# A change to a kernel

A Trainium2 kernel in raw Bass. Each change is traced through the code before it is run; then its result is given, and at the end why.

## The inputs

From the reference program:

~~~python
D_MODEL = 1024
BATCH = 1
SEQ = 256
DEPTH = 1
D_MIX = D_MODEL
RWKV_WIDTH = D_MIX // 2
RWKV_HEAD_DIM = 64
RWKV_HEADS = RWKV_WIDTH // RWKV_HEAD_DIM
DECAY_LORA = 64
ICLR_LORA = 64
GATE_LORA = 128
GLA_V_WIDTH = D_MIX - RWKV_WIDTH
GLA_HEADS = 4
GLA_DV = GLA_V_WIDTH // GLA_HEADS
GLA_DK = GLA_DV // 2
GLA_K_WIDTH = GLA_HEADS * GLA_DK
GLA_GATE_LORA = 16
GLA_TAU = 16.0
GLA_CHUNK = 16
N_GROUPS = 4
EXPERTS_PER_GROUP = 8
N_EXPERTS = N_GROUPS * EXPERTS_PER_GROUP
TOP_K = 2
D_EXPERT = 512
MOE_BLOCK = 128
RMS_EPS = 1e-6
RWKV_GN_EPS = 64e-5
RWKV_SPLITS = (RWKV_WIDTH, RWKV_WIDTH, RWKV_WIDTH, DECAY_LORA, DECAY_LORA, ICLR_LORA, ICLR_LORA, GATE_LORA)
GLA_SPLITS = (GLA_K_WIDTH, GLA_K_WIDTH, GLA_V_WIDTH, GLA_GATE_LORA, GLA_GATE_LORA, GLA_V_WIDTH)
RWKV_COLS = sum(RWKV_SPLITS)
D_IN_PROJ = RWKV_COLS + sum(GLA_SPLITS)
DEPTH_2 = 2
GRID_W = 64
CTX_LEN = 256
HEAD_DIM = 64
A_HEADS = 8
A_KV_HEADS = 2
A_GROUP = A_HEADS // A_KV_HEADS
B_HEADS = 4
C_GROUPS = 4
def setup_inputs(seed=0):
    out = dict(first_inputs(seed))
    for name, value in second_inputs(seed + 1).items():
        if name != "x":
            out[name + "_2"] = value
    return out
def setup_inputs(seed=0):
    import zlib
    import numpy as np
    out = dict(_drawn_inputs(seed))
    spreads = {}
    factors = {'rw_w2_f': 2.878,
     'rw_w2_b': 5.372,
     'rw_a0_b': 3.223,
     'rw_k_k': 2.775,
     'rw_ln_b': 8.0,
     'moe_b_coarse': 5.755,
     'moe_b_fine': 4.007,
     'norm_g_2': 2.901,
     'qk_g_2': 8.0,
     'diff_lam_2': 5.869,
     'diff_subln_g_2': 6.459}
    for name, (base, spread) in spreads.items():
        noise = np.random.default_rng([zlib.crc32(name.encode()), seed]).standard_normal(out[name].shape)
        drawn = base * np.exp(spread * noise) if base else spread * noise
        out[name] = jnp.asarray(drawn.astype(out[name].dtype))
    for name, factor in factors.items():
        out[name] = (out[name] * factor).astype(out[name].dtype)
    return out
~~~

## The kernel

This version passes the check below. Parts that the changes do not touch are left out, as marked.

~~~python
from contextlib import ExitStack
import math
import numpy as np
import concourse.bass as bass
from concourse import mybir
F32 = mybir.dt.float32
F32R = mybir.dt.float32r
BF16 = mybir.dt.bfloat16
U16 = mybir.dt.uint16
I32 = mybir.dt.int32
ACT = mybir.ActivationFunctionType
ALU = mybir.AluOpType
# ... lines 13 to 15 left out
KT = D // P
TX = 256
T2 = 2 * TX
# ... lines 19 to 22 left out
EPG = 8
NE = NG * EPG
DE = 512
DFF = 2816
NMOD = 9
RMS_EPS = 1e-6
GN_EPS = 64e-5
KAPPA = math.exp(-0.5)
TAU = 16.0
SLAB = 2048
NSLOT = 9
RCOL = 64
NXTRA = 1
FB = 256
FT = FB // P
S_WIN = 0
N_WIN = 14
# ... lines 40 to 47 stand in the diff
NOVF = (2 * TX - 1) // (CAP + 1)
NB = NE + NOVF
PERIOD = 8
OV_AT = (1, 4, 7)
MAIN_AT = (0, 2, 3, 5, 6)
NPER = NOVF // len(OV_AT)
GB = 8
NGR = -(-NB // GB)
E_SLABS = 6
N_EXP = NE * E_SLABS
B_FFN = DFF // FB
N_MOE = NB * E_SLABS
S_LAYER = S_MOE + N_MOE
SKEW = N_MOE % (NSLOT + NXTRA)
CTX_FIRST = 5
L_FFN0 = 0
L_WIN = 3 * B_FFN
# ... lines 65 to 72 left out
    return 2 + 5 * (n - 4) if n >= 4 else 0
def merge_half(h):
    return L_MERGE + 4 * h + (h > 1)
V_BRANCH = [merge_half(h) + 3 for h in range(6)]
VIRTUAL = sorted(V_BRANCH + [V_SRC, V_OUT, V_OUT + 1])
DRAM_LAYER = S_MOE + N_EXP
D_MERGE = L_MERGE
D_WOUT = D_MERGE + 18
D_FFN1 = D_WOUT + 4
D_LAYER = D_FFN1 + 3 * B_FFN
N_DRAM = DRAM_LAYER + 2 * D_LAYER
N_ATT = 33
SMALL = [("ln1", 8), ("mu", 15), ("w0", 8), ("a0", 8), ("kk", 4), ("ka", 4), ("rk", 4), ("lnw", 4),
         ("lnb", 4), ("gb", 4), ("gn", 4), ("ln2", 8), ("lnf", 8), ("rb", 36), ("ng", 48), ("qkg", 8),
         ("sub", 2), ("lam", 8), ("bada", 144), ("c", 16), ("eps", 3),
         ("erow", 31), ("eblk", 62)]
MIXP = [("router", 288), ("w2", 512), ("a2", 512), ("g2", 512), ("gw2", 256)]
# ... lines 90 to 99 stand in the diff
        out[name] = (at, n)
        at += n
    return out, at
def build(nc, slabs, xT, ctxT, small, mixp, attc, keepc, maskc, out):
    SM, NSM = places(SMALL)
    MP, NMP = places(MIXP)
    CA, NCA = places(ATTC)
    CK, NCK = places(KEEPC)
    CM, NCM = places(MASKC)
    ctx = ExitStack()
    with ctx:
        def sb(name, n):
            return ctx.enter_context(nc.sbuf_tensor(name, [P, n], F32))
        ring_at = -(-nc.sbuf_base // 32) * 32
        ring = sb("ring", NSLOT * SLAB)
        keep = sb("keep", NCK)
        par = sb("par", NSM)
# ... lines 117 to 124 left out
        rs = sb("rs", T2)
        RSR = rs[:, 0:RCOL]
        YVR, GSR = rs[0:32, 0:RCOL], rs[0:16, RCOL:2 * RCOL]
        tiny = sb("tiny", 100)
        wk_at = -(-nc.sbuf_base // 32) * 32
        wk = sb("wk", 18464)
# ... lines 131 to 156 left out
        bank = [ctx.enter_context(nc.psum_tensor(f"bank{i}", [P, 512], F32)) for i in range(8)]
# ... lines 158 to 166 left out
        AC = v3(ac_, 0, KT, T2)
        MOD = v4(mods, 0, 2, 72, 2)
        IDENT = keep[:, CK["ident"][0]:CK["ident"][0] + P]
        O1024 = keep[:, CK["o1024"][0]:CK["o1024"][0] + P]
# ... lines 171 to 173 left out
        def pc(name, i=0, n=1):
            o = SM[name][0] + i
            return par[:, o:o + n]
# ... lines 177 to 194 left out
        W_KDS = W_Y + 1024
        KDS = v3(wk, W_KDS, 4, TX)
        W_TAIL = W_KDS + 1024
        W1 = wk[:, W_TAIL:W_TAIL + 512]
        SA = wk[:, W_TAIL + 512:W_TAIL + 1024]
        ST = v3(wk, W_TAIL + 1024, 4, HD)
        BTK = wk[:, W_TAIL + 1280:W_TAIL + 1792]
        KHK = wk[:, W_TAIL + 1792:W_TAIL + 2304]
# ... lines 203 to 228 left out
        VG = v3(wk, W_TAIL, 2, 512)
        KGT = v4(wk, W_TAIL + 1024, 2, 2, P)
        STG = v4(wk, W_TAIL + 1536, 2, 2, P)
# ... lines 232 to 241 left out
        COMB = v3(rs, 0, 2, NE)
# ... lines 243 to 257 left out
        PB = v3(rs, 64, 2, GB * NGR)
        RH = v4(rs, 160, 2, GB * NGR, 2)
        OVE = rs[:, 352:352 + NOVF].bitcast(I32)
        OVN = rs[:, 368:369].bitcast(I32)
# ... lines 262 to 301 left out
        ACR = v3(over("acr", ac_at, 0, KT * T2), 0, KT, T2)
        PR = [[ac_[:, 1024 * q + 512 * m:1024 * q + 512 * m + 512] for m in range(2)] for q in range(2)]
        PTR = [[v3(ac_, 2048 + 1024 * q + 512 * m, 4, P) for m in range(2)] for q in range(2)]
        GS = [QK[:, 4, :], wk[:, 15360:15872]]
        GTMP = [wk[:, 8704:9216], wk[:, 17920:18432]]
        ca = {n: cst[:, o:o + k] for n, (o, k) in CA.items()}
        CS = ca["cs"].rearrange("p (a b) -> p a b", a=2)
        AMOD = v3(tiny, 16, 8, 2)
        GMOD = v3(tiny, 32, 8, 2)
        NM = tiny[:, 48:52]
        RSUM = tiny[:, 52:56]
        RREC = tiny[:, 56:60]
        LAMV = tiny[:, 60:64]
        LAME = tiny[:, 64:66]
        NLAM = tiny[:, 66:67]
        SUBS = tiny[:, 68:69]
        SEL32 = tiny[:, 16:48]
# ... lines 319 to 325 stand in the diff
            return sems[name]
        for name in (
            "consts xin ctxin attin sq ss sd hs hn xr slab_used proj projc shifted lin lora sig vtr vtrc cpre exps "
            "prep kk kks kk2 kkq kkd ktr ktrc mat matc w1 w1c sa sac yb ybc stp stc "
            "gu_ gu2 gln gpre gexp gprep gtr gtrc gmat gmatc gst gstc go goc ym ymc ysq yv yvd ybon ybc2 yg gsq gss "
            "gssd gsil mixr wo silc adm adr adt modc lam lamd lame lg rout2 gg uu sl fm fh av dd ad whi wlo hh hl "
            "qp qs qss qsd qn qr qd vt vtc f1 f1c f2 f2c sc nmx ex pn tr trc pv pvc ysq2 yss ysd ybd gp pj gsg gt wo2 "
            "xj dve_step act_step outd selb ones io tk tkh tkl ovf mo csz sel32").split():
            sems[name] = ctx.enter_context(nc.semaphore("s_" + name))
        for g in range(2):
            for name in ("ao", "x1", "x1c", "tb", "tu"):
                sems[f"{name}{g}"] = ctx.enter_context(nc.semaphore(f"s_{name}{g}"))
        reused = {"csq": ("w1", 4), "css": ("ktr", 2), "csd": ("ktrc", 2), "chs": ("w1c", 4), "chn": ("sa", 4),
                  "chh": ("sac", 4), "chl": ("yb", 4), "cgg": ("ybc", 4), "cuu": ("lora", 4), "csl": ("sig", 2),
                  "cfm": ("cpre", 2), "cfh": ("exps", 2), "cav": ("prep", 2), "cdd": ("stp", 2), "cad": ("stc", 2), "rx": ("kk", 1), "rxe": ("kks", 1), "posd": ("kkq", 1),
                  "s4": ("ao0", 24), "st": ("ao1", 24), "gi": ("x10", 28), "xe": ("x11", 28), "tki": ("tb0", 24),
                  "tke": ("tb1", 24), "gd": ("tu0", 28), "ge": ("tu1", 28), "pr": ("x1c0", 24), "yd": ("x1c1", 24),
# ... lines 343 to 352 left out
        def slot(n):
            if n < S_MOE:
                return n % NSLOT, n // NSLOT
            if n < S_LAYER:
                s, turn = (n - S_MOE) % (NSLOT + NXTRA), (n - S_MOE) // (NSLOT + NXTRA)
                return s, turn + (S_MOE // NSLOT if s < NSLOT else 0)
            s = (n - S_LAYER + SKEW) % NSLOT
            before = [m for m in range(S_LAYER, n) if (m - n) % NSLOT == 0 and (m - S_LAYER) % N_LAYER not in VIRTUAL]
            return s, S_MOE // NSLOT + N_MOE // (NSLOT + NXTRA) + (s < SKEW) + len(before)
        def slab(n):
            s = slot(n)[0]
            return ring[:, s * SLAB:(s + 1) * SLAB] if s < NSLOT else xtra
# ... lines 365 to 371 left out
        def slab_wait(eng, n, i=None, turns=0):
            s, turn = slot(n)
            value = 16 * (turn + 1)
            eng.wait_ge(ld[s], value if i is None else i * (16 * turns) + value)
# ... lines 376 to 479 left out
        def _(sp):
            sp.dma_start(xt_[:, :].rearrange("p (k t) -> p k t", k=KT)[:, :, 0:TX], xT).then_inc(sem("xin"), 16)
            for n in range(NSLOT):
                if n == 2:
                    sp.wait_ge(sem("consts"), 64)
                sp.dma_start(slab(n), slabs[n]).then_inc(ld[n], 16)
            with sp.Fori(0, S_MOE // NSLOT - 1) as i:
                for j in range(NSLOT):
                    sp.wait_ge(sem("slab_used"), i * NSLOT + (j + 1))
                    sp.dma_start(slab(j), slabs[bass.ds(i * NSLOT + (NSLOT + j), 1)].rearrange("a p n -> (a p) n")
                                 ).then_inc(ld[j], 16)
            def slot_free(n):
                k = n - S_MOE
# ... lines 493 to 498 left out
            def expert_load(b, n, j):
                slot_free(n)
                e, over_ = block_of(b)
                if not over_:
                    sp.dma_start(slab(n), slabs[S_MOE + E_SLABS * e + j]).then_inc(ld[slot(n)[0]], 16)
                else:
                    src = slabs[bass.ds(over_e[e] * E_SLABS + (S_MOE + j), 1)].rearrange("a p n -> (a p) n")
                    sp.dma_start(slab(n), src, cond=over_n > e).then_inc(ld[slot(n)[0]], 16)
# ... lines 507 to 515 left out
            for b in range(NB + 1):
# ... lines 517 to 519 left out
                if b < NB:
# ... lines 521 to 523 left out
                    for j in range(4):
                        if j == 2 and b in UNIT_AT:
                            unit_load(UNIT_AT[b])
                        expert_load(b, S_MOE + gu_slab(b, j), j)
                if b:
                    for j in range(2):
                        expert_load(b - 1, S_MOE + dn_slab(b - 1, j), 4 + j)
            at = DRAM_LAYER
            for n in range(S_LAYER, NSLABS):
# ... lines 533 to 535 left out
                sp.dma_start(slab(n), slabs[at]).then_inc(ld[slot(n)[0]], 16)
# ... lines 537 to 542 left out
        def _(pool):
# ... lines 544 to 548 left out
            for n in range(N_SPL):
                slab_wait(pool, S_WIN + n)
                pool.wait_ge(sem("whi"), n + 1)
                pool.tensor_tensor(wlo_of(S_WIN + n), slab(S_WIN + n), ww[n % 3][:, :].bitcast(F32), ALU.subtract
# ... lines 553 to 602 left out
            for l in range(2):
                for i in range(13):
# ... lines 605 to 607 left out
                    slab_wait(pool, n)
                    pool.wait_ge(sem("aw"), count("aw", N_ATT * l + i + 1))
                    pool.tensor_tensor(wlo_of(n), slab(n), att_whi(l, i).bitcast(F32), ALU.subtract
# ... lines 611 to 615 left out
        def _(pe):
            owed = [0]
            def used(n):
                owed[0] += n
            def group(o, pairs, signal=None, ready=None):
                last = None
                for k, (a, b) in enumerate(pairs):
                    if ready is not None:
                        name, base = ready
                        if k * KT % len(pairs) == 0:
                            pe.wait_ge(sem(name), base + k * KT // len(pairs) + 1)
                    last = pe.matmul(o, a, b, start=k == 0, stop=k == len(pairs) - 1)
                    if k == 0 and owed[0] and len(pairs) > 1:
                        last.then_inc(sem("slab_used"), owed[0])
                        owed[0] = 0
                if signal is not None:
                    last.then_inc(sem(signal), 1)
# ... lines 633 to 639 stand in the diff
                tiles = (3, 4, 0, 5, 6, 7) if n == 4 else (0, 6, 7)
                for j in tiles:
                    if j:
                        pe.wait_ge(sem("sq"), KT * n + j + 1)
                    else:
                        pe.wait_ge(sem("sacc"), count("sacc", added(n)))
                    for c in range(rows):
                        mm = pe.matmul(bank[3][0:rows, 0:RCOL], pc("erow", 15 - c, rows), HT[:, j, c * RCOL:(c + 1) * RCOL],
                                       start=j == tiles[0] and c == 0, stop=j == 7 and c == rows - 1)
                        if owed[0]:
                            mm.then_inc(sem("slab_used"), owed[0])
                            owed[0] = 0
                mm.then_inc(sem("ss"), 1)
                pe.wait_ge(sem("rrow"), count("rrow", n - 3))
                for c in range(rows):
                    mm = pe.matmul(bank[4][:, c * RCOL:(c + 1) * RCOL], IDENT[0:rows, c:c + 1].to_broadcast([rows, P]),
                                   RSR[0:rows, :], start=c == 0, stop=c == rows - 1)
                mm.then_inc(sem("rsb"), 1)
            def w8(n, half):
                s = slab(n).rearrange("p (k c) -> p k c", k=KT)
                return [s[:, k, half * P:(half + 1) * P] for k in range(KT)]
            ada_n = [0]
            def ada_t(g):
                pe.wait_ge(sem("adr"), g + 1)
                for h in range(2):
                    t = pe.matmul(bank[6 + g % 2][:, 256 + 32 * h:288 + 32 * h],
                                  SROW[:, h * P:(h + 1) * P], SEL32, start=True, stop=True)
                t.then_inc(sem("adt"), 1)
            def ada(k):
                for _ in range(k):
                    n = ada_n[0]
                    g, i = divmod(n, ADA_G)
# ... lines 672 to 682 stand in the diff
                                       start=i == 0 and k < 4, stop=last and k >= 4)
                        if k == 0 and owed[0]:
                            mm.then_inc(sem("slab_used"), owed[0])
                            owed[0] = 0
                    if last:
                        mm.then_inc(sem("adm"), 1)
# ... lines 689 to 696 stand in the diff
            def lora(d, b0):
                lo = 64 * d
                for kind, (wname, tile) in enumerate((("w2", 12), ("a2", 13))):
                    for j in range(4):
                        mm = pe.matmul(b3(b0 + 2 * kind + j // 2, 2)[:, j % 2, :],
                                       mp(wname)[lo:lo + 64, j * P:(j + 1) * P],
                                       p_tile(tile)[lo:lo + 64, :], start=True, stop=True)
                    mm.then_inc(sem("lora"), 1)
            for n in range(N_WIN):
                if n < N_SPL:
                    pe.wait_ge(sem("wlo"), n + 1)
                else:
                    slab_wait(pe, S_WIN + n)
                wait_at(pe, sem("projc"), n - 3)
                hi = ww[n % 3][:, :].rearrange("p (k c) -> p k c", k=KT)
                lo = wlo_of(S_WIN + n).rearrange("p (k c) -> p k c", k=KT)
                for half in range(2):
# ... lines 714 to 747 left out
            for d in range(2):
                if d:
                    pe.wait_ge(sem("ybc"), 2)
                    lora(1, 0)
                    ada(ADA_PREP)
# ... lines 753 to 760 left out
                for step in range(2):
# ... lines 762 to 774 left out
                    ada(ADA_MAT)
# ... lines 776 to 778 left out
                    for lv in range(7):
# ... lines 780 to 809 left out
                        if lv:
                            ada(1)
# ... lines 812 to 864 left out
            ada(ADA_GLA)
# ... lines 866 to 888 left out
            ada(ADA_GMAT)
# ... lines 890 to 908 left out
            mm.then_inc(sem("ym"), 1)
            pe.wait_ge(sem("ysq"), 1)
            for r in range(16):
                mm = pe.matmul(bank[2][0:32, 0:RCOL], pc("eblk", 30 - 2 * r, 32),
                               SQM[:, r // 4, r % 4 * RCOL:(r % 4 + 1) * RCOL], start=r == 0, stop=r == 15)
            mm.then_inc(sem("yv"), 1)
            pe.wait_ge(sem("ybon"), 1)
            for j in range(4):
                mm = pe.matmul(b3(j // 2, 2)[:, j % 2, :], BO64, TB[:, j, :], start=True, stop=True)
            mm.then_inc(sem("ybc2"), 1)
            for j in range(4):
                mm = pe.matmul(b3(4 + j // 2, 2)[:, j % 2, :], mp("g2")[:, j * P:(j + 1) * P], p_tile(14),
                               start=True, stop=True)
            mm.then_inc(sem("yg"), 1)
            pe.wait_ge(sem("yvr"), count("yvr", 1))
            for r in range(32):
                part, c = slice(r % 2 * 64, r % 2 * 64 + 64), r // 2 % 8 * RCOL
# ... lines 926 to 931 stand in the diff
                               SQM[:, r // 4, r % 4 * RCOL:(r % 4 + 1) * RCOL], start=r == 0, stop=r == 15)
            mm.then_inc(sem("gss"), 1)
            pe.wait_ge(sem("yvc"), count("yvc", 1))
            pe.wait_ge(sem("gsr"), count("gsr", 1))
            for r in range(16):
# ... lines 937 to 943 stand in the diff
                for half in range(2):
# ... lines 945 to 956 stand in the diff
                        mm = pe.transpose(bank[4 + 2 * tt + half][:, k * P:(k + 1) * P],
                                          H1[:, 4 * half + k, tt * P:(tt + 1) * P], IDENT)
                    mm.then_inc(sem("tk"), 1)
            pe.wait_ge(sem("selb"), 1)
            pe.wait_ge(sem("io"), 1)
            incl = MASK4[:, 0, P:2 * P]
            pe.matmul(bank[2][:, 0:NE], incl, SELB[:, 0, :], start=True, stop=True)
            pe.matmul(bank[2][:, NE:2 * NE], ONEB, SELB[:, 0, :], start=True, stop=False)
            pe.matmul(bank[2][:, NE:2 * NE], incl, SELB[:, 1, :], start=False, stop=True)
            pe.matmul(bank[2][:, 2 * NE:3 * NE], ONEB, SELB[:, 0, :], start=True, stop=False)
            pe.matmul(bank[2][:, 2 * NE:3 * NE], ONEB, SELB[:, 1, :], start=False, stop=True).then_inc(sem("posd"), 1)
            def put(o, a, b, start, stop, signal=None):
                mm = pe.matmul(o, a, b, start=start, stop=stop)
                if signal is not None:
                    mm.then_inc(sem(signal), 1)
                elif owed[0]:
                    mm.then_inc(sem("slab_used"), owed[0])
# ... lines 974 to 1004 left out
            def ctx_sums():
                for j in range(KT):
                    pe.wait_ge(sem("csq"), count("csq", j + 1))
                    put(bank[1][:, 0:TX], O1024, CHT[:, j, :], j == 0, j == KT - 1, "css" if j == KT - 1 else None)
# ... lines 1009 to 1032 left out
            def gate_up(b):
                for j in range(4):
                    n = S_MOE + gu_slab(b, j)
                    if b == 0:
                        pe.wait_ge(sem("xe"), count("xe", j + 1))
                    slab_wait(pe, n)
                    w = slab(n).rearrange("p (k f c) -> p k f c", k=2, f=NST)
# ... lines 1040 to 1046 left out
            def down_rows(b):
                pe.wait_ge(sem("pr"), count("pr", b + 1))
                for j in range(2):
                    n = S_MOE + dn_slab(b, j)
                    slab_wait(pe, n)
                    w = slab(n).rearrange("p (k f c) -> p k f c", k=2, f=NST)
# ... lines 1053 to 1437 left out
        def _(act):
# ... lines 1439 to 1443 left out
            def split_slab(ph, rel, i=None):
                n, un = ph["s0"] + rel, ph["unroll"]
                slab_wait(act, n, i, 3 * un // NSLOT)
                if i is not None or rel >= 3 or ph["norm"] == 7:
                    wait_at(act, sem("slab_used"), n - 2, i, 3 * un)
                act.activation(whi_of(rel), slab(n), ACT.Copy).then_inc(sem("whi"), 1)
            def split_att(l, i):
                n = att_slab(l, i)
                slab_wait(act, n)
                act.activation(att_whi(l, i), slab(n), ACT.Copy).then_inc(sem("aw"), 1)
# ... lines 1454 to 1456 left out
            def branch_high(l, br, k, tq):
                hi, _, full = branch_src(l, br)
                act.activation(hi[:, k, 0:tq], full[:, k, 0:tq], ACT.Copy).then_inc(sem("bh"), 1)
            def merged(l, j, tq):
                act.activation(merged_high(l, j)[:, 0:tq], AC[:, j, 0:tq], ACT.Copy).then_inc(sem("oh"), 1)
            def norm(n, T, ph=None, high=None):
                if ph is not None:
                    split_slab(ph, 0)
                    split_slab(ph, 1)
                sq = AC if n <= 3 else HT
                if n == 0:
                    act.wait_ge(sem("xin"), 16)
                elif n <= 3:
                    act.wait_ge(sem("xr"), n)
                for j in range(KT):
                    if n >= 4:
                        act.wait_ge(sem("xj"), 8 * (n - 4) + j + 1)
# ... lines 1474 to 1480 stand in the diff
                if n >= 3:
                    l, k = (n - 3) // 3, (n - 3) % 3
                    if ph is not None:
                        for j in range(KT):
                            act.wait_ge(sem("hs"), 8 * (n - 3) + j + 1)
                            for half in range(T // TX):
                                c = slice(half * TX, (half + 1) * TX)
                                ins = act.activation(high[j][:, c], HT[:, j, c], ACT.Identity,
                                                     bias=MOD[:, l, 24 * k + j, half:half + 1])
                            ins.then_inc(sem("hh"), 1)
                        return
                    for j in range(KT + 1):
                        if j < KT:
                            act.wait_ge(sem("hs"), 8 * (n - 3) + j + 1)
                            for half in range(T // TX):
                                o = HT[:, j, half * TX:(half + 1) * TX]
                                ins = act.activation(o, o, ACT.Identity, bias=MOD[:, l, 24 * k + j, half:half + 1],
# ... lines 1498 to 1502 left out
            ada_n = [0]
            def ada(k):
                for n in range(ada_n[0], ada_n[0] + k):
                    g = n // ADA_G
                    if n % ADA_G == ADA_G - 1 or n == N_ADA - 1:
                        act.wait_ge(sem("adm"), g + 1)
                        if g:
                            act.wait_ge(sem("adt"), g)
                        act.activation(SROW, bank[6 + g % 2][:, 0:FB], ACT.Copy).then_inc(sem("adr"), 1)
                ada_n[0] += k
            def split_in(n):
                slab_wait(act, S_WIN + n)
                if n >= 3:
                    act.wait_ge(sem("slab_used"), S_WIN + n - 2)
                act.activation(ww[n % 3][:, :], slab(S_WIN + n), ACT.Copy).then_inc(sem("whi"), 1)
# ... lines 1518 to 1526 left out
            act.activation(CSIL[:, :, 30:32], pc("c", 0, 16).rearrange("p (a b) -> p a b", b=2), ACT.Silu
                           ).then_inc(sem("silc"), 1)
            def decays(d, b0):
                for kind, (dst, bias) in enumerate(((SG_, "w0"), (BT, "a0"))):
                    act.wait_ge(sem("lora"), 2 * d + kind + 1)
                    for j in range(4):
                        ins = act.activation(dst[:, j, :], b3(b0 + 2 * kind + j // 2, 2)[:, j % 2, :], ACT.Sigmoid,
                                             bias=pc(bias, 4 * d + j))
# ... lines 1535 to 1542 left out
            for n in range(N_WIN):
                if n == 8:
# ... lines 1545 to 1548 left out
                    act.activation(SQM, SQM, ACT.Sqrt).then_inc(sem("kkq"), 1)
# ... lines 1550 to 1562 left out
            for d in range(2):
                if d:
                    decays(1, 0)
                    ada(ADA_PREP // 3)
                    powers(1)
                    ada(ADA_PREP - ADA_PREP // 3)
# ... lines 1569 to 1571 left out
                for step in range(2):
                    u = 2 * d + step
                    ada(ADA_MAT)
                    for lv in range(1, 7):
# ... lines 1576 to 1580 left out
                        ada(1)
# ... lines 1582 to 1591 left out
            act.activation(AB_, AB_, ACT.Ln, bias=pc("eps", 2)).then_inc(sem("gln"), 1)
# ... lines 1593 to 1596 left out
            ada(2)
# ... lines 1598 to 1602 left out
            act.activation(CRG, CRG, ACT.Exp, scale=1 / TAU).then_inc(sem("gexp"), 1)
            ada(ADA_GLA - 2)
            act.wait_ge(sem("gtr"), 2)
            act.activation(KGT.rearrange("p a b c -> p (a b c)"), bank[4][:, :], ACT.Copy).then_inc(sem("gtrc"), 1)
            ada(ADA_GMAT)
            for par in range(2):
                act.wait_ge(sem("go"), par + 1)
                for tt in range(2):
                    ins = act.activation(OT[:, par:4:2, tt * P:(tt + 1) * P], b3(par, 4)[:, 2 * tt:2 * tt + 2, :],
                                         ACT.Copy)
                ins.then_inc(sem("goc"), 1)
            act.activation(SIL, GOG, ACT.Silu).then_inc(sem("gsil"), 1)
            act.wait_ge(sem("ymc"), 1)
            act.activation(SQM, CEN, ACT.Square).then_inc(sem("ysq"), 1)
            act.wait_ge(sem("yv"), 1)
            act.activation(YVR, bank[2][0:32, 0:RCOL], ACT.Sqrt, bias=pc("eps", 1)[0:32, :]).then_inc(sem("yvd"), 1)
            act.activation(SQM, OT, ACT.Square).then_inc(sem("gsq"), 1)
# ... lines 1620 to 1627 stand in the diff
            def gathered(g, q):
                act.wait_ge(sem("gi"), count("gi", 4 * g + q + 1))
                if g >= 2:
                    act.wait_ge(sem("gd"), count("gd", GB * (g - 1)))
                act.activation(XG[g % 2][:, 2 * q:2 * q + 2, :, :], bank[3 if g else 3 + q][:, :].rearrange("p (k b s) -> p k b s", k=2, b=GB), ACT.Copy
                               ).then_inc(sem("xe"), 1)
            def owned(g, b):
                act.wait_ge(sem("tki"), count("tki", g + 1))
                act.activation(TW[:, GB * g:GB * g + GB, :], bank[b][:, 0:2 * GB].rearrange("p (b s) -> p b s", s=2), ACT.Copy
                               ).then_inc(sem("tke"), 1)
            for n, i in enumerate((0, 2, 1, 3)):
                act.wait_ge(sem("tk"), n + 1)
                act.activation(HTK[0][:, i // 2, (i % 2) * 512:(i % 2) * 512 + 512], bank[4 + i][:, :], ACT.Copy
                               ).then_inc(sem("tkh"), 1)
            for q in range(4):
                gathered(0, q)
            CXT = XT[:, :, TX:T2]
# ... lines 1645 to 1648 left out
            def ctx_root():
                act.wait_ge(sem("css"), count("css", 1))
                act.activation(RSC, bank[1][:, 0:TX], ACT.Sqrt, bias=pc("eps", 0)).then_inc(sem("csd"), 1)
            def ctx_shift():
                for j in range(KT + 1):
                    if j < KT:
                        act.wait_ge(sem("chs"), count("chs", j + 1))
                        act.activation(CHT[:, j, :], CHT[:, j, :], ACT.Identity, bias=MOD[:, 0, j, 1:2],
# ... lines 1657 to 1743 left out
            for l in range(2):
# ... lines 1745 to 1757 left out
                for i in range(14):
# ... lines 1759 to 1772 left out
                    if i >= 1:
# ... lines 1774 to 1776 left out
                        act.activation(RQ[(i - 1) % 2][:, 0:T], bank[2 + (i - 1) % 2][:, 0:T], ACT.Sqrt,
                                       bias=pc("eps", 0)).then_inc(sem("qsd"), 1)
# ... lines 1779 to 1801 left out
                def exps(n):
# ... lines 1803 to 1806 left out
                    for m in range(2):
                        c = 2 * (n % 2) + m
                        act.activation(PR[n % 2][m][:, k0:T2], bank[c][:, k0:T2], ACT.Exp, bias=NM[:, c:c + 1],
# ... lines 1810 to 1836 left out
                for h in range(4):
                    act.wait_ge(sem("yss"), 4 * l + h + 1)
                    act.activation(YS[h][:, 0:tq], bank[4 + h][:, 0:tq], ACT.Sqrt, bias=pc("eps", 0)).then_inc(sem("ysd"), 1)
# ... lines 1840 to 1871 left out
        def _(dve):
# ... lines 1873 to 1878 left out
            def split_slab(ph, rel, i=None):
                n, un = ph["s0"] + rel, ph["unroll"]
                wait_at(dve, sem("whi"), ph["w0"] + rel + 1, i, 3 * un)
                slab_wait(dve, n, i, 3 * un // NSLOT)
                tt_(wlo_of(n), slab(n), whi_of(rel).bitcast(F32), ALU.subtract).then_inc(sem("wlo"), 1)
            def scales(n):
                l, k = divmod(n - 3, 3)
                then(ts_(AMOD, MOD[:, l, 24 * k + 8:24 * k + 16, :], 1.0, None, ALU.add))
                w = pc("ng", 24 * l + 8 * k, 8).rearrange("p (a b) -> p a b", b=1)
                then(tt_(AMOD, AMOD, w.to_broadcast([P, 8, 2]), ALU.mult))
            def norm(n, T, ph=None, h0=None, high=None):
# ... lines 1890 to 1894 left out
                dve.wait_ge(sem("sd"), n + 1)
                if n <= 3:
                    root = rs[:, 0:T]
# ... lines 1898 to 1927 left out
                for j in range(KT):
                    w = pc(("ln1", "ln2", "lnf")[n], j)
                    o = (HT[:, j, 0:TX], H1[:, j, :], XT[:, j, 0:TX])[n]
                    ins = stt(o, XT[:, j, 0:TX], w, rs[:, 0:TX], ALU.mult, ALU.mult)
# ... lines 1932 to 1937 left out
            ada_n, ada_due = [0], [0]
            def ada(k):
                ada_due[0] += k
                while ada_n[0] < N_ADG and (ada_due[0] == N_ADA or ada_due[0] >= ADA_G * (ada_n[0] + 1) + ADA_TURN):
                    g = ada_n[0]
                    m = min(ADA_G, N_ADA - ADA_G * g)
                    dve.wait_ge(sem("adt"), g + 1)
                    bias = pc("bada", 2 * ADA_G * g, 2 * m).rearrange("p (s a b) -> p s a b", a=2, b=1)
                    tt_(mods[:, 4 * ADA_G * g:4 * ADA_G * g + 4 * m].rearrange("p (s a b) -> p s a b", a=2, b=2),
                        bank[6 + g % 2][:, 256:320].rearrange("p (a s b) -> p s a b", a=2, b=2)[:, 0:m],
                        bias.to_broadcast([P, m, 2, 2]), ALU.add).then_inc(sem("modc"), 1)
                    ada_n[0] += 1
# ... lines 1950 to 1957 left out
            for n in range(8):
# ... lines 1959 to 1965 left out
                mu = pc("mu", 2 * n, w).rearrange("p (a b) -> p a b", b=1)
                then(tt_(sh, sh, mu.to_broadcast([P, w, TX]), ALU.mult))
                tt_(p, p, sh, ALU.add).then_inc(sem("shifted"), 1)
                if n == 3:
                    dve.wait_ge(sem("shifted"), 4)
                    for j in range(4):
                        ins = ts_(KK[:, j, :], p_tile(4 + j), pc("kk", j), None, ALU.mult)
                    then(ins)
                    ts_(OMKA, pc("ka", 0, 4), -1.0, 1.0, ALU.mult, ALU.add)
# ... lines 1975 to 1989 left out
            for d in range(2):
# ... lines 1991 to 1998 left out
                if d:
                    ada(ADA_PREP // 3)
                for j in range(4):
                    ins = ts_(KH[:, j, :], BT[:, j, :], pc("ka", j), OMKA[:, j:j + 1], ALU.mult, ALU.add)
# ... lines 2003 to 2012 left out
                if d:
                    ada(ADA_PREP - ADA_PREP // 3)
                for step in range(2):
# ... lines 2016 to 2020 left out
                    ada(ADA_MAT)
# ... lines 2022 to 2026 left out
                    for lv in range(7):
# ... lines 2028 to 2043 left out
                        if lv:
                            ada(1)
# ... lines 2046 to 2054 left out
            for d in range(2):
                for j in range(2):
                    ins = ts_(U_[:, 2 * d + j, :], b3(d, 2)[:, j, :], pc("gb", 2 * d + j), None, ALU.add)
# ... lines 2058 to 2067 left out
            ada(2)
# ... lines 2069 to 2074 left out
            ada(ADA_GLA - 2)
# ... lines 2076 to 2085 left out
            ada(ADA_GMAT)
# ... lines 2087 to 2091 left out
            for j in range(4):
                ins = ts_(TB[:, j, :], TB[:, j, :], pc("rk", j), None, ALU.mult)
# ... lines 2094 to 2101 left out
            for j in range(4):
                ins = ts_(CEN[:, j, :], CEN[:, j, :], pc("lnw", j), pc("lnb", j), ALU.mult, ALU.add)
            then(ins)
            dve.wait_ge(sem("ybc2"), 1)
            for h in range(2):
                ins = stt(TB[:, 2 * h:2 * h + 2, :], b3(h, 2), 64.0, PT_[:, 8 + 2 * h:10 + 2 * h, :], ALU.mult, ALU.mult)
            then(ins)
            then(tt_(CEN, CEN, TB, ALU.add))
            dve.wait_ge(sem("gssd"), 1)
            dve.reciprocal(GSR, GSR).then_inc(sem("gsr"), 1)
            dve.wait_ge(sem("yg"), 1)
            for h in range(2):
                tt_(MIX[:, 2 * h:2 * h + 2, :], CEN[:, 2 * h:2 * h + 2, :], b3(4 + h, 2), ALU.mult)
            dve.wait_ge(sem("gsil"), 1)
            dve.wait_ge(sem("gsb"), count("gsb", 1))
            for h in range(2):
                ins = tt_(OT[:, 2 * h:2 * h + 2, :], OT[:, 2 * h:2 * h + 2, :], b3(2 + h, 2), ALU.mult)
            then(ins)
# ... lines 2120 to 2132 stand in the diff
            then(ins)
            def b1(r, n):
                return r.rearrange("p (a b) -> p a b", b=1).to_broadcast([P, 2, n])
            def first(out_, values, best, eq, count):
                n = out_.shape[2]
                then(tt_(eq, values, b1(best, n), ALU.is_equal))
                for tt in range(2):
                    ins = dve.tensor_tensor_scan(count[:, tt, :], RESET[:, 1:1 + n], eq[:, tt, :], 0.0, ALU.mult, ALU.add)
                then(ins)
                then(stt(out_, count, 1.0, eq, ALU.is_equal, ALU.mult))
            coarse, fine = LG[:, :, 0:NG], LG[:, :, NG:NG + NE]
            then(dve.tensor_reduce(R1[0], coarse, AX_X, ALU.max))
            tt_(RC[0], coarse, b1(R1[0], NG), ALU.subtract)
            first(RC[3], coarse, R1[0], RC[1], RC[2])
            then(ts_(RC[3], RC[3], 1.0, 1e30, ALU.subtract, ALU.mult))
            then(tt_(RT[0].rearrange("p t (g e) -> p t g e", g=NG), fine.rearrange("p t (g e) -> p t g e", g=NG),
                     RC[3].rearrange("p t (g e) -> p t g e", e=1).to_broadcast([P, 2, NG, EPG]), ALU.add))
# ... lines 2150 to 2240 left out
            def ctx_scale():
                then(ts_(AMODC, MOD[:, 0, 8:16, 1], 1.0, None, ALU.add))
                tt_(AMODC, AMODC, pc("ng", 0, 8), ALU.mult)
# ... lines 2244 to 2294 left out
            def ffn(ph, after=None):
# ... lines 2296 to 2313 left out
                def down(b, i):
                    for m in range(nd):
# ... lines 2316 to 2327 left out
                        else:
                            o = AC[:, m * per:(m + 1) * per, 0:T]
                            (tt_(o, o, s, ALU.add) if b else dve.tensor_copy(o, s)).then_inc(sem("ad"), 1)
                def step(b, i):
                    last = b == ph["nb"] - 1
                    if last:
                        dve.wait_ge(sem("ad"), a0 + nd * (b - 1))
                        for j in range(KT):
                            ins = gated(j, AC[:, j, :])
# ... lines 2337 to 2358 left out
            for l in range(2):
# ... lines 2360 to 2364 left out
                lm = pc("lam", 4 * l, 4).rearrange("p (a b) -> p a b", b=2)
# ... lines 2366 to 2370 left out
                ts_(SUBS, pc("sub", l), 1.0 - lam_init, None, ALU.mult)
# ... lines 2372 to 2374 left out
                for i in range(14):
                    if i < 13:
# ... lines 2377 to 2380 left out
                        stt(QK[:, t, 0:T], bank[QB[i % 3]][:, 0:T], pc("qkg", 4 * l + row), r, ALU.mult, ALU.mult
# ... lines 2382 to 2429 left out
                def merged_low(j):
                    dve.wait_ge(sem("oh"), count("oh", 8 * l + j + 1))
                    tt_(ACR[:, j, 0:tq], AC[:, j, 0:tq], merged_high(l, j)[:, 0:tq].bitcast(F32), ALU.subtract
                        ).then_inc(sem("ol"), 1)
                def att_low(i):
                    n = att_slab(l, i)
                    slab_wait(dve, n)
                    dve.wait_ge(sem("aw"), count("aw", N_ATT * l + i + 1))
                    tt_(wlo_of(n), slab(n), att_whi(l, i).bitcast(F32), ALU.subtract).then_inc(sem("al"), 1)
# ... lines 2439 to 2457 left out
                for n in range(24):
# ... lines 2459 to 2464 left out
                    if n < 8:
                        tt_(AC[:, j, 0:tq], a, b, ALU.mult).then_inc(sem("gt"), 1)
                    else:
                        then(tt_(GTMP[n % 2][:, 0:tq], a, b, ALU.mult))
                        tt_(AC[:, j, 0:tq], AC[:, j, 0:tq], GTMP[n % 2][:, 0:tq], ALU.add).then_inc(sem("gt"), 1)
# ... lines 2470 to 2495 left out
def _cols(w, c0, n):
    out = np.zeros((P, KT, FB), np.float32)
    out[:, :, 0:n] = w[:, c0:c0 + n].reshape(KT, P, n).transpose(1, 0, 2)
    return out.reshape(P, SLAB)
def _rows(w, r0):
    return w[r0:r0 + FB].reshape(FT, P, D).transpose(1, 0, 2).reshape(P, SLAB)
# ... lines 2502 to 2536 left out
    inv = np.power(np.float32(10000.0), -np.arange(nf, dtype=np.float32) / np.float32(nf)).astype(np.float32)
    row = np.repeat(np.arange(rows, dtype=np.float32), grid_w)
    col = np.tile(np.arange(grid_w, dtype=np.float32), rows)
    ang = np.concatenate([row[:, None] * inv, col[:, None] * inv], -1)
    cos, sin = (np.tile(f(ang).T, (4, 1)) for f in (np.cos, np.sin))
    return np.concatenate([cs, np.cos(b) * norm, -np.sin(b) * norm, cos, sin], 1).astype(np.float32)
def _slabs(g):
    out = np.empty((N_DRAM, P, SLAB), np.float32)
    w = g["w_in"][0]
    rw = 3 * RW + 2 * 64 + 2 * 64 + 128
    q, k, v = rw, rw + 256, rw + 512
    gl, og = rw + 1024, rw + 1056
    gates = np.zeros((D, P), np.float32)
    gates[:, 0:16] = w[:, gl:gl + 16]
    gates[:, 32:48] = w[:, gl + 16:gl + 32]
    w = np.concatenate([w[:, 0:rw], w[:, q:q + 256], w[:, k:k + 256], gates, w[:, v:v + 512], w[:, og:og + 512]], 1)
    for n in range(N_WIN):
# ... lines 2554 to 2560 stand in the diff
        first = at + max(3 * b - 1, 0)
        out[first], out[first + 1] = gate, up
        out[at + 3 * b + (4 if b < nb - 1 else 2)] = down
    for e in range(NE):
        m = S_MOE + E_SLABS * e
        gu = np.stack([g["moe_w_gate"][0, e], g["moe_w_up"][0, e]], axis=1)
        for j in range(4):
            out[m + j] = gu[2 * j * P:(2 * j + 2) * P].reshape(2, P, 2 * DE).transpose(1, 0, 2).reshape(P, SLAB)
        for j in range(2):
            out[m + 4 + j] = _rows(g["moe_w_down"][0, e], j * FB)
    for l in range(2):
        s = DRAM_LAYER + D_LAYER * l
        for f, at in enumerate((L_FFN0, D_FFN1)):
            wi, wo = g["ffn_wi_2"][l, f], g["ffn_wo_2"][l, f]
            for b in range(B_FFN):
                block_slabs(s + at, B_FFN, b, _cols(wi, b * FB, FB), _cols(wi, DFF + b * FB, FB), _rows(wo, b * FB))
# ... lines 2577 to 2579 left out
        for c0, cols in ((None, 2), (512, 1), (768, 2), (1280, 2)):
            for c in range(cols):
                src = w[:, heads] if c0 is None else w
                out[s + L_WIN + o] = _cols(src, (c0 or 0) + c * FB, FB)
# ... lines 2584 to 2589 left out
        for at, br in enumerate((0, 2, 1)):
            b = wb[br][heads] if br == 0 else wb[br]
            for h in range(2):
                m = s + D_MERGE + 6 * at + 3 * h
                for c in range(2):
                    out[m + c] = _cols(w, 2816 + D * br + (2 * h + c) * FB, FB)
                out[m + 2] = b[:, h * 512:(h + 1) * 512].reshape(4, P, 512).transpose(1, 0, 2).reshape(P, SLAB)
        for n in range(4):
            out[s + D_WOUT + n] = _cols(g["w_out_2"][l], n * FB, FB)
    return out
def _small(g):
# ... lines 2601 to 2622 left out
    put("eps", np.array([[RMS_EPS, GN_EPS, 1.0]]))
# ... lines 2624 to 2660 left out
~~~

## The check

Each version is built for the chip and then run in the instruction-level simulator with its race detector on. The run must end, and the outputs must be finite and agree with the reference within bounds. A version can fail by a data race, a semaphore race, a deadlock, NaN or inf, wrong values, a read of memory that it has not written, or a refusal by the build. The simulator fills memory that was never written with NaN and refuses most reads of bytes that still belong to an earlier tile. The race detector takes semaphore waits and drains, with what follows from them, as order. Queue order serves between TensorE's matmuls and transposes, except in the row-tile case below; on another engine it does not order a compute instruction's write after an earlier compute instruction's read, whatever the distance. It also counts as data races, when nothing orders them, two engines on one PSUM bank and 32-partition quadrant, reads included; two matmuls from different row tiles of one tiling mode into one bank and quadrant; and two Pool instructions in which different Q7 cores both read or both write the same 16 partitions, the cores being counted from each operand's start partition. A wait on an engine's compute instruction covers its earlier compute instructions. Most reads of SBUF or PSUM bytes last written under another tensor's name are refused, padding included.

## Change 1, to the kernel above

~~~diff
--- before.py
+++ after.py
@@ -40,8 +40,11 @@
 N_SPL = 8
 S_ADA = S_WIN + N_WIN
 N_ADA = 2 * NMOD * D // FB
-S_WOUT = S_ADA + N_ADA
-S_MOE = S_WOUT + 4
+N_LATE = 8
+S_WOUT = S_ADA + N_ADA - N_LATE
+S_MOE = S_ADA + N_ADA + 4
+def ada_slab(n):
+    return S_ADA + n + (4 if n >= N_ADA - N_LATE else 0)
 CAP = 32
 NCAP = TX // CAP - 1
 NLEAD = 7
@@ -90,10 +93,11 @@
 ATTC = [("cs", 1024), ("c128", 128), ("s128", 128), ("cos", 256), ("sin", 256)]
 KEEPC = [("ident", 128), ("o1024", 128), ("o128", 128), ("bo64", 128), ("rot", 128)]
 MASKC = [("mask4", 1024), ("level", 1792), ("reset", 1024)]
+NORM_BANK = (7, 5, 7, 7)
 ADA_G = 16
 N_ADG = -(-N_ADA // ADA_G)
 ADA_TURN = 3
-ADA_PREP, ADA_MAT, ADA_GLA, ADA_GMAT = 12, 1, 16, 8
+ADA_PREP, ADA_MAT, ADA_GLA, ADA_GMAT, ADA_NORM = 12, 1, 10, 4, 4
 def places(layout):
     at, out = 0, {}
     for name, n in layout:
@@ -319,7 +323,7 @@
         whl = over("whl", wk_at, W_BT, KT * TX)
         WHL = v3(whl, 0, KT, TX)
         ww = [over(f"ww{i}", wk_at, o, SLAB) for i, o in enumerate((W_KR, W_VT, W_KDS))]
-        SROW = wk[:, W_TAIL + 2304:W_TAIL + 2560]
+        SROW = rs[:, TX:T2]
         CSIL = v3(wk, W_TAIL + 2560, 8, 62)
         sems = {}
         def sem(name):
@@ -633,7 +637,7 @@
             def norm(n, T):
                 for j in range(KT):
                     pe.wait_ge(sem("sq"), KT * n + j + 1)
-                    mm = pe.matmul(bank[7][:, 0:T], O1024, AC[:, j, 0:T], start=j == 0, stop=j == KT - 1)
+                    mm = pe.matmul(bank[NORM_BANK[n]][:, 0:T], O1024, AC[:, j, 0:T], start=j == 0, stop=j == KT - 1)
                 mm.then_inc(sem("ss"), 1)
             def root_rows(n, T):
                 rows = T // RCOL
@@ -672,11 +676,11 @@
                     if n == 0:
                         pe.wait_ge(sem("silc"), 1)
                         pe.wait_ge(sem("sel32"), 1)
-                    slab_wait(pe, S_ADA + n)
+                    slab_wait(pe, ada_slab(n))
                     if i == 0 and g >= 2:
                         pe.wait_ge(sem("modc"), g - 1)
                     last = i == ADA_G - 1 or n == N_ADA - 1
-                    s = slab(S_ADA + n).rearrange("p (k c) -> p k c", k=KT)
+                    s = slab(ada_slab(n)).rearrange("p (k c) -> p k c", k=KT)
                     for k in range(KT):
                         strip = slice(32 * (k % 4), 32 * (k % 4) + 32)
                         mm = pe.matmul(bank[6 + g % 2][strip, 0:FB], CSIL[:, k, 30 - 2 * i:62 - 2 * i], s[:, k, :],
@@ -689,8 +693,6 @@
                     used(1)
                     if g and i == ADA_TURN - 1:
                         ada_t(g - 1)
-                    if n == N_ADA - 1:
-                        ada_t(g)
                     ada_n[0] += 1
             pe.wait_ge(sem("consts"), 64)
             norm(0, TX)
@@ -926,6 +928,7 @@
                 mm = pe.matmul(bank[2 + r // 16][part, c:c + RCOL], IDENT[0:32, r:r + 1].to_broadcast([32, 64]),
                                YVR, start=True, stop=True)
             mm.then_inc(sem("yvb"), 1)
+            ada(ADA_NORM)
             pe.wait_ge(sem("gsq"), 1)
             for r in range(16):
                 mm = pe.matmul(bank[6][0:16, 384:384 + RCOL], pc("erow", 15 - r, 16),
@@ -937,7 +940,7 @@
                 mm = pe.matmul(bank[2 + r // 8][:, r % 8 * RCOL:(r % 8 + 1) * RCOL],
                                IDENT[0:16, r:r + 1].to_broadcast([16, P]), GSR, start=r % 8 == 0, stop=r % 8 == 7)
             mm.then_inc(sem("gsb"), 1)
-            ada(N_ADA - ada_n[0])
+            ada(N_ADA - N_LATE - ada_n[0])
             pe.wait_ge(sem("mixr"), 1)
             for n in range(4):
                 slab_wait(pe, S_WOUT + n)
@@ -945,12 +948,17 @@
                     group(b3(n, 2)[:, half, :], [(w, MIX[:, k, :]) for k, w in enumerate(w8(S_WOUT + n, half))],
                           "wo" if half else None)
                 used(1)
+            pe.wait_ge(sem("adr"), N_ADG - 1)
             norm(1, TX)
+            ada(N_LATE)
             pe.wait_ge(sem("hn"), 16)
             router = mp("router").rearrange("p (k n) -> p k n", k=KT)
             for tt in range(2):
                 group(bank[tt][:, 0:36], [(H1[:, k, tt * P:(tt + 1) * P], router[:, k, :]) for k in range(KT)],
                       "lg" if tt else None)
+                if tt == 0:
+                    ada_t(N_ADG - 1)
+            pe.wait_ge(sem("modc"), N_ADG)
             for half in range(2):
                 for tt in range(2):
                     for k in range(4):
@@ -1474,7 +1482,7 @@
                     act.activation(sq[:, j, 0:T], XT[:, j, 0:T], ACT.Square).then_inc(sem("sq"), 1)
                 act.wait_ge(sem("ss"), n + 1)
                 if n <= 3:
-                    act.activation(rs[:, 0:T], bank[7][:, 0:T], ACT.Sqrt, bias=pc("eps", 0)).then_inc(sem("sd"), 1)
+                    act.activation(rs[:, 0:T], bank[NORM_BANK[n]][:, 0:T], ACT.Sqrt, bias=pc("eps", 0)).then_inc(sem("sd"), 1)
                 else:
                     act.activation(RSR[0:T // RCOL, :], bank[3][0:T // RCOL, 0:RCOL], ACT.Sqrt, bias=pc("eps", 0)[0:T // RCOL, :]
                                    ).then_inc(sem("sd"), 1)
@@ -1620,8 +1628,10 @@
             act.wait_ge(sem("gss"), 1)
             act.activation(GSR, bank[6][0:16, 384:384 + RCOL], ACT.Sqrt, bias=pc("eps", 0)[0:16, :], scale=D / P
                            ).then_inc(sem("gssd"), 1)
-            ada(N_ADA - ada_n[0])
+            ada(ADA_NORM)
+            ada(N_ADA - N_LATE - ada_n[0])
             norm(1, TX)
+            ada(N_LATE)
             act.wait_ge(sem("rx"), count("rx", 1))
             act.activation(RC[0], RC[0], ACT.Exp)
             act.activation(RT[1], RT[1], ACT.Exp).then_inc(sem("rxe"), 1)
@@ -2120,13 +2130,15 @@
             for h in range(4):
                 ins = stt(MIX[:, 4 + h, :], OT[:, h, :], pc("gn", h), SIL[:, h, :], ALU.mult, ALU.mult)
             ins.then_inc(sem("mixr"), 1)
-            ada(N_ADA - ada_due[0])
+            ada(ADA_NORM)
+            ada(N_ADA - N_LATE - ada_due[0])
             for n in range(4):
                 dve.wait_ge(sem("wo"), n + 1)
                 x = XT[:, 2 * n:2 * n + 2, 0:TX]
                 ins = tt_(x, x, b3(n, 2), ALU.add)
             ins.then_inc(sem("xr"), 1)
             norm(1, TX)
+            ada(N_LATE)
             dve.wait_ge(sem("lg"), 1)
             for tt in range(2):
                 ins = tt_(LG[:, tt, :], bank[tt][:, 0:36], pc("rb", 0, 36), ALU.add)
@@ -2554,7 +2566,7 @@
         out[S_WIN + n] = _cols(w, n * FB, FB)
     for n in range(N_ADA):
         l, c = divmod(n, N_ADA // 2)
-        out[S_ADA + n] = _cols(g["w_ada_2"][l], c * FB, FB)
+        out[ada_slab(n)] = _cols(g["w_ada_2"][l], c * FB, FB)
     for n in range(4):
         out[S_WOUT + n] = _cols(g["w_out"][0], n * FB, FB)
     def block_slabs(at, nb, b, gate, up, down):
~~~

### Trace

1. Hunks in order.
- `N_LATE = 8`; `S_WOUT` drops by 8; `S_MOE` is rewritten; `ada_slab` shifts late slabs by 4.
- `NORM_BANK = (7, 5, 7, 7)`; `ADA_GLA` 16→10, `ADA_GMAT` 8→4, new `ADA_NORM` 4.
- `SROW` moves from `wk` to `rs[:, 256:512]`.
- PE `norm` writes `bank[NORM_BANK[n]]`.
- PE `ada` waits on and reads `ada_slab(n)`.
- The final `ada_t(g)` leaves `ada`, with its `adr` wait and `adt` increment.
- PE `ada(ADA_NORM)` after `yvb`.
- The PE remainder stops 8 short.
- PE: `adr` wait, `ada(N_LATE)` after norm 1, `ada_t(4)` between the router groups, `modc` wait before the transposes into banks 4–7.
- ACT Sqrt reads `bank[NORM_BANK[n]]`.
- ACT and DVE `ada` calls are split the same way.
- The host writes `out[ada_slab(n)]`.

2. Counts. `N_ADA` = 2·9·1024/256 = 72, `S_ADA` = 14, `N_ADG` = 5 (16, 16, 16, 16, 8). `S_MOE` = 90 as before, `S_WOUT` = 78. On each engine the RWKV part runs 12 + 2·2·(1+6) = 40 slabs. GLA takes n = 40–49, GMAT 50–53, NORM 54–57, the remainder 64 − 58 = 6 gives 58–63, late 64–71. The late eight are group 4, in bank 6. Group 3 (48–63) is in bank 7.

3. Slab order. n = 0 → 14, n = 63 → 77, wout 78–81, n = 64 → 82, n = 71 → 89. PE consumes them in that order and the host uses the same mapping. SP loads slab m once `slab_used` ≥ m − 8. Can a debt stall the ring? After wout one unit is owed and `norm` does not pay it, so `slab_used` is 81. Slab 82 needs 74, and the k = 0 matmul of n = 64 pays. Slab 89 needs 81, already reached. The unit owed after n = 71 is paid by the first matmul of the tt = 0 router `group`, which has 8 pairs. No stall.

4. Group 2 turn-round. ACT's `ada(ADA_GLA - 2)` covers 42–49 and copies bank 6 at n = 47 (`adm` ≥ 3, `adt` ≥ 2), giving `adr` = 3 before its `gtr` wait. PE's `ada_t(2)` sits at n = 50, now in GMAT, and waits `adr` ≥ 3. DVE's threshold is 16·3 + 3 = 51: not met at 50, met at 54, so DVE reads `bank[6][:, 256:320]` in its `ada(ADA_GMAT)` after `adt` ≥ 3. Can the `gss` matmuls into `bank[6][0:16, 384:]` collide with that read? PE first waits `ybon` to read `TB`, and DVE scales `TB` after its `ada(ADA_GMAT)`. The `ybon` increment is left out; on that DVE write or later, it covers the read.

5. Bank 7 stays open from n = 48 to n = 63. The Trainium skill's "PSUM — Partial Sum Buffer" warns that a `first_mm` matmul clears the written-bits of the whole bank in its quadrants, so a foreign start in bank 7 would lose sums silently. Printed matmuls in that span: `ada_t(2)` and `gss` in bank 6, `yv` bank 2, `ybc2` banks 0–1, `yg` banks 4–5, `yvb` and `gsb` banks 2–3. None is in bank 7. The banks of PE lines 866–888 and 890–908 are left out. The `ada` matmuls contract over 128 partitions into bank 7 while the neighbouring `IDENT[0:32]` matmuls write banks 2–3, so no bank is shared between them.

6. Tail sequence, tested for a cycle.
- PE: n = 63 gives `adm` 4; `mixr`; wout; wait `adr` ≥ 4; norm gives `ss` 2.
- ACT: after `gssd`, n = 63 waits `adm` 4 and `adt` 3 (given at n = 50), gives `adr` 4, then norm 1.
- DVE at 64 is below 67, so it waits for nothing, gives `xr`, waits `sd` 2 and writes `H1`.
- PE late: n = 64 waits `modc` ≥ 3 (step 4); n = 66 runs `ada_t(3)`, `adt` 4; n = 71 gives `adm` 5.
- ACT n = 71 waits `adm` 5 and `adt` 4, gives `adr` 5.
- PE waits `hn` 16, which follows DVE's norm and precedes DVE's `ada(N_LATE)`; then `ada_t(4)`, `adt` 5, `lg`.
- DVE at 72 handles g = 3 and g = 4, `modc` 4 and 5, then waits `lg`.
- PE's `modc` ≥ 5 is met.
Every wait has an earlier producer, each semaphore from one engine in fixed steps.

7. Bank 5 for norm 1. Earlier reader: DVE reads `b3(4 + h, 2)` before the instruction carrying `mixr`, and PE waits `mixr`. Later writer: the transpose into bank 5 follows `hn` 16, which follows `sd` 2 on ACT's Sqrt. `ada_t(3)` writes bank 7 while that Sqrt may read bank 5, a different bank. Closed on both sides.

8. Banks 6 and 7 in the late phase. PE writes bank 6 at n = 64. ACT's `GSR` read of bank 6 is ordered by `gssd` → `gsr`, DVE's group 2 read by `modc` ≥ 3. The `gss` start precedes group 4's `start=i == 0 and k < 4`. ACT's copy of bank 7 precedes `ada_t(3)` by `adr` 4; DVE's read follows `adt` 4. ACT's copy of bank 6 precedes `ada_t(4)` by `adr` 5; DVE's read follows `adt` 5. For g = 4, m = 8 reads `pc("bada", 128, 16)`, inside 144. The transposes into banks 6 and 7 would meet DVE's reads; `pe.wait_ge(sem("modc"), N_ADG)` orders them.

9. `SROW` in `rs[:, 256:512]`. Shape is [128, 256] fp32 in SBUF, legal as ACT output and as matmul operand. ACT writes all of it under the name `rs` before each `ada_t` (`adr`), and rewrites it after `adt` ≥ g. Norms 0 and 1 use `rs[:, 0:256]`; `YVR` and `GSR` use 0:128. With `NOVF` = 511//33 = 15, `NB` = 47, `NGR` = 6: `RH` spans 160:352, `OVE` 352:367, `OVN` 368. These overlap `SROW`. Can routing overwrite it before `ada_t(4)` has read it? DVE's routing code follows its `ada(N_LATE)`, which waits `adt` ≥ 5, carried by the last matmul that reads `SROW`. The lines writing those views are left out; DVE writes there are ordered by that wait.

10. Reads moved later. `SEL32 = tiny[:, 16:48]` is now read up to `ada_t(4)` and shares bytes with `AMOD` and `GMOD`. `scales` computes `n - 3` and belongs to norms from 3 on, after DVE's `adt` ≥ 5 wait. `CSIL` at `W_TAIL + 2560` (496 floats) is read through n = 71 while DVE writes `H1`; the definition of `H1` is left out. `MOD` readers come after DVE's `modc` 5 write: `ctx_scale` through DVE's own wait in the `then(ins)` that follows the `lg` wait, `ctx_shift` through `chs`.

11. Weighing. The printed lines show no certain fault: slab order, semaphore counts, bank ownership and accumulation flags all close. What stays open lies in omitted lines: use of banks 6 and 7 in the GLA stage, and the place of `H1` against `CSIL`. The riskiest printed access is the transposes into banks 6–7 against DVE's late reads, closed by `pe.wait_ge(sem("modc"), N_ADG)`; next is `SROW` over `RH`, closed by `dve.wait_ge(sem("adt"), g + 1)`. The version is expected to pass, with a data race the likeliest alternative.

Verdict before the run: it passes the check (chance of passing: 72 in 100).

### Result

The version passed the check.

## Why change 1 passed

A near version failed with a data race:

~~~text
PsumBankConflict: PSUM bank conflict (core 0): PE WRITE(bank7) and the earlier Activation READ(bank7) both use PSUM bank 7, partitions 0-31, and nothing orders them: the earlier instruction is Activation instruction #166 and engine PE is only synchronized with Activation instructions through #165.
Prior Instruction I-22625 : ACT Activation wait:S[s_ss]>=2 out=[dt.float32@rs_set:[[512, 128], [1, 256]]] in=[dt.float32@bank7_set:[[512, 128], [1, 256]], dt.float32@par_set+345:[[441, 128], [1, 1]], 1, 0] func=ActivationFunctionType.Sqrt  update:S[s_sd]++1
[cut]
~~~

From that version to this one:

~~~diff
--- before.py
+++ after.py
@@ -94,4 +94,5 @@
 KEEPC = [("ident", 128), ("o1024", 128), ("o128", 128), ("bo64", 128), ("rot", 128)]
 MASKC = [("mask4", 1024), ("level", 1792), ("reset", 1024)]
+NORM_BANK = (7, 5, 7, 7)
 ADA_G = 16
 N_ADG = -(-N_ADA // ADA_G)
@@ -637,5 +638,5 @@
                 for j in range(KT):
                     pe.wait_ge(sem("sq"), KT * n + j + 1)
-                    mm = pe.matmul(bank[7][:, 0:T], O1024, AC[:, j, 0:T], start=j == 0, stop=j == KT - 1)
+                    mm = pe.matmul(bank[NORM_BANK[n]][:, 0:T], O1024, AC[:, j, 0:T], start=j == 0, stop=j == KT - 1)
                 mm.then_inc(sem("ss"), 1)
             def root_rows(n, T):
@@ -1482,5 +1483,5 @@
                 act.wait_ge(sem("ss"), n + 1)
                 if n <= 3:
-                    act.activation(rs[:, 0:T], bank[7][:, 0:T], ACT.Sqrt, bias=pc("eps", 0)).then_inc(sem("sd"), 1)
+                    act.activation(rs[:, 0:T], bank[NORM_BANK[n]][:, 0:T], ACT.Sqrt, bias=pc("eps", 0)).then_inc(sem("sd"), 1)
                 else:
                     act.activation(RSR[0:T // RCOL, :], bank[3][0:T // RCOL, 0:RCOL], ACT.Sqrt, bias=pc("eps", 0)[0:T // RCOL, :]
~~~

The change defers eight slabs with `ada(N_LATE)`, issued on PE straight after `norm(1, TX)`. There group 4 reaches `i == ADA_TURN - 1` at n = 66 and runs `ada_t(3)`, which writes `bank[6 + g % 2]`, bank 7, columns 256:320. Its `adr` ≥ 4 wait covers only ACT's copy of group 3, which precedes ACT's norm 1.

In the near version the norm 1 Sqrt (`wait:S[s_ss]>=2`, `update:S[s_sd]++1`) read `bank7_set` columns 0:256. The message says PE was synchronized with Activation only through #165, while the Sqrt is #166. The PE instruction is cut from the message; it is likely `ada_t(3)`, PE's first printed bank 7 write after the norm.

The rule comes from the check and from the Trainium skill's "PSUM — Partial Sum Buffer": two engines on one bank and quadrant collide even on disjoint columns. Message and page agree.

`NORM_BANK = (7, 5, 7, 7)` moves the norm 1 sum and its Sqrt to bank 5. PE's `mixr` wait orders DVE's earlier read of `b3(4 + h, 2)`, and the `hn` 16 wait precedes the transposes into bank 5. In the original kernel every `ada_t` ran before norm 1, so bank 7 was safe there. The chip was not run.

The trace in hindsight. Step 7 decided it: it saw `ada_t(3)` writing bank 7 while the norm 1 Sqrt reads bank 5, the pair the near version likely collides on.

Step 4 rested on the left-out `ybon` increment. Step 5 left the banks of the GLA stage open, step 7 took `hn` 16 after `sd` 2 from a partly omitted DVE norm, step 9 assumed the writers of `RH`, `OVE` and `OVN`, and step 10 lacked the place of `H1` against `CSIL`. The pass settles these for the simulator's race detector and the reference comparison only.

To carry over. When TensorE work is deferred past another stage, list the PSUM banks it writes and check each against banks that ScalarE or VectorE may still be reading there. Compare by bank and quadrant, not by column, and find the wait that covers that specific read.
